# A change to a kernel

A Trainium2 kernel in Tile. Each change is traced through the code before it is run; then its result is given, and at the end why.

## The inputs

From the reference program:

~~~python
D_MODEL = 2048
BATCH = 1
SEQ = 256
DEPTH = 2
N_MIXERS = 2
N_SSD_LAYERS = (DEPTH + 1) // 2
N_DSA_LAYERS = DEPTH // 2
DN_ALPHA = (2.0 * DEPTH) ** 0.25
DN_BETA = (8.0 * DEPTH) ** -0.25
LN_EPS = 1e-5
RMS_EPS = 1e-6
SSD_EXPAND = 2
SSD_D_INNER = SSD_EXPAND * D_MODEL
SSD_HEAD_DIM = 64
SSD_N_HEADS = SSD_D_INNER // SSD_HEAD_DIM
SSD_N_GROUPS = 8
SSD_HEADS_PER_GROUP = SSD_N_HEADS // SSD_N_GROUPS
SSD_D_STATE = 128
SSD_D_CONV = 4
SSD_CHUNK = 256
SSD_CONV_DIM = SSD_D_INNER + 2 * SSD_N_GROUPS * SSD_D_STATE
SSD_IN_DIM = SSD_D_INNER + SSD_CONV_DIM + SSD_N_HEADS
SSD_NORM_GROUP = SSD_D_INNER // SSD_N_GROUPS
DSA_N_HEADS = 32
DSA_HEAD_DIM = 128
DSA_WIDTH = DSA_N_HEADS * DSA_HEAD_DIM
DSA_Q_RANK = 512
DSA_KV_RANK = 256
IDX_N_HEADS = 16
IDX_HEAD_DIM = 64
IDX_TOPK = 256
Q_BLOCK = 128
DSA_IN_DIM = DSA_Q_RANK + DSA_KV_RANK + IDX_HEAD_DIM + IDX_N_HEADS + DSA_WIDTH
kernel_name = 'hybrid_ssd_dsa_deepnorm'
~~~

The reference program's inputs, by name, type and shape:

~~~text
x: float32 [1, 256, 2048]
ssd_w_in: float32 [1, 2048, 10304]
ssd_conv_w: float32 [1, 4, 6144]
ssd_conv_b: float32 [1, 6144]
ssd_dt_bias: float32 [1, 64]
ssd_a_log: float32 [1, 64]
ssd_d_skip: float32 [1, 64]
ssd_norm_g: float32 [1, 4096]
ssd_w_out: float32 [1, 4096, 2048]
dsa_w_in: float32 [1, 2048, 4944]
dsa_q_norm_g: float32 [1, 512]
dsa_kv_norm_g: float32 [1, 256]
dsa_w_uq: float32 [1, 512, 4096]
dsa_w_uk: float32 [1, 32, 256, 128]
dsa_w_uv: float32 [1, 32, 256, 128]
dsa_w_idx_q: float32 [1, 512, 1024]
dsa_w_out: float32 [1, 4096, 2048]
ln_g: float32 [2, 2048]
ln_b: float32 [2, 2048]
~~~

## The kernel

This version passes the check below. Parts that the changes do not touch are left out, as marked.

~~~python
import math
from contextlib import ExitStack
import concourse.bass as bass
import concourse.tile as tile
from concourse import mybir
from concourse.masks import make_identity
from concourse._compat import with_exitstack
F32 = mybir.dt.float32
F32R = mybir.dt.float32r
I32 = mybir.dt.int32
U16 = mybir.dt.uint16
AF = mybir.ActivationFunctionType
ALU = mybir.AluOpType
PSUM = bass.MemoryType.PSUM
P = 128
T = 256
D = 2048
KT = D // P
NG = 8
NH1 = 64
NH2 = 32
NIX = 16
ALPHA = 4.0 ** 0.25
LN_EPS = 1e-5
RMS_EPS = 1e-6
ATT_SCALE = 128.0 ** -0.5
BIG = 1.5e38
GONE = -3.4e38
MAGIC = 1597463007.0
# ... lines 30 to 32 left out
PC_CONV = 0
PC_NORM = 240
PC_SKIP = 272
PC_LNG = 304
PC_LNB = 320
PC_QG = 336
PC_KVG = 340
PC_N = 342
RAW = 4
SPLIT = 4
DT_AT = 4
ON_ACT = 1
EARLY = 8
HELD = 6
LAST = 8
AHEAD = 2
MOVING, STILL, KEYS, TWO = range(4)
class Unit:
    def __init__(self, src, width, pe, use):
        self.src, self.width, self.pe, self.use = src, width, pe, use
class Stream:
    def __init__(self, nc, wraw, whi, wlo):
        self.nc, self.wraw, self.whi, self.wlo = nc, wraw, whi, wlo
        self.units, self.starts, self.active, self.behind = [], {}, [], []
        self.raws, self.parts, self.halfway = {}, {}, {}
        self.pos = self.ready = 0
        self.limit = 1 << 30
        self.homes = {}
        self.wide = 0
        self.extra = {}
    def add(self, src, width, pe, use):
        self.units.append(Unit(src, width, pe, use))
        return len(self.units) - 1
    def side(self, i, gen, behind=False):
        self.starts.setdefault(i, []).append((behind, gen))
    def load(self, i):
        if i < len(self.units):
            u = self.units[i]
            r = self.wraw.tile([P, 1024], F32, tag="raw", name=f"raw{i}")
            dst = r[:, :u.width]
            if len(u.src.shape) == 3:
                dst = dst.rearrange("p (b c) -> p b c", b=u.src.shape[1])
            self.nc.sync.dma_start(dst, u.src)
            self.raws[i] = r
    def convert_halves(self, i):
        r = self.raws.pop(i)
        h, l = self.parts[i] = self.places(i)
        for k in range(2):
            c = slice(k * 512, (k + 1) * 512)
            self.nc.scalar.activation(h[:, c], r[:, c], AF.Copy)
            self.nc.vector.tensor_sub(l[:, c], r[:, c], h[:, c].bitcast(F32))
        self.ready += 1
# ... lines 85 to 97 left out
    def places(self, i):
        u = self.units[i]
        if i in self.homes:
            pool, o = self.homes[i]
            t = [pool.tile([P, 1088], F32R, tag=k, name=f"{k}{i}") for k in ("hi", "lo")]
        else:
            o = 16 if u.use == STILL else 0
            t = [pool.tile([P, 1088], F32R, tag=k, name=f"{k}{i}")
                 for pool, k in ((self.whi, "hi"), (self.wlo, "lo"))]
# ... lines 107 to 111 left out
    def finish(self, i, eng):
        if i in self.halfway:
            eng.tensor_sub(*self.halfway.pop(i))
        self.load(i + RAW)
    def start(self, i):
        assert i == self.ready
        self.convert(i, None, later=True)
        self.ready += 1
    def convert_to(self, end, eng=None):
        while self.ready < min(end, self.limit):
            self.convert(self.ready, eng or self.nc.vector)
            self.ready += 1
    def run(self, end):
        while self.pos < end:
            i = self.pos
            self.convert_to(i + SPLIT)
            self.wide = self.extra.get(i, self.wide)
            self.units[i].pe(*self.parts.pop(i))
            for behind, (fn, *a) in self.starts.pop(i, []):
                (self.behind if behind else self.active).append(fn(*a))
            self.active = [g for g in self.active if next(g, self) is not self]
            self.behind = [g for g in self.behind if next(g, self) is not self]
            self.pos += 1
    def drain(self):
        for g in self.active + self.behind:
            for _ in g:
                pass
        self.active, self.behind = [], []
@with_exitstack
def trunk_kernel(ctx: ExitStack, tc: tile.TileContext, x, xt, w1, wdt, dtp, prm, wo1,
# ... lines 142 to 144 left out
    cpool = ctx.enter_context(tc.tile_pool(name="cpool", bufs=1))
    big = ctx.enter_context(tc.tile_pool(name="big", bufs=1))
    wraw = ctx.enter_context(tc.tile_pool(name="wraw", bufs=RAW))
    whi = ctx.enter_context(tc.tile_pool(name="whi", bufs=SPLIT))
    wlo = ctx.enter_context(tc.tile_pool(name="wlo", bufs=SPLIT))
    dram = ctx.enter_context(tc.tile_pool(name="dram", bufs=1, space=bass.MemoryType.DRAM))
    p_acc = ctx.enter_context(tc.tile_pool(name="p_acc", bufs=3, space=PSUM))
    p_y = ctx.enter_context(tc.tile_pool(name="p_y", bufs=2, space=PSUM))
    p_m = ctx.enter_context(tc.tile_pool(name="p_m", bufs=2, space=PSUM))
    p_s = ctx.enter_context(tc.tile_pool(name="p_s", bufs=1, space=PSUM))
    st = Stream(nc, wraw, whi, wlo)
    v = nc.vector
    def acc_tile(name):
        return p_acc.tile([P, 512], F32, tag="acc", name=name)
    def y_tile(name):
        return p_y.tile([P, 512], F32, tag="y", name=name)
    def m_tile(name):
        return p_m.tile([P, 512], F32, tag="m", name=name)
    def s_tile(name):
        return p_s.tile([P, 512], F32, tag="s", name=name)
    xT = big.tile([P, KT, 2 * T], F32R, tag="A", name="xT")
    scr = big.tile([P, 8192], F32, tag="C", name="scr")
    xr = scr[:, 0:4096].rearrange("p (k t) -> p k t", k=KT)
    w_dt = scr[:, 4096:5120].rearrange("p (k c) -> p k c", k=KT)
    par = cpool.tile([P, PC_N], F32, tag="par", name="par")
    convh = par[:, PC_CONV:PC_CONV + 240]
    dtb = cpool.tile([P, 2], F32, tag="dtb", name="dtb")
    ident = cpool.tile([P, P], F32, tag="ident", name="ident")
    make_identity(nc, ident)
    cmask = cpool.tile([P, 384], F32, tag="cmask", name="cmask")
# ... lines 175 to 178 left out
    yg = [big.tile([P, KT, 2 * T], F32R, tag="B", name="yg0"), None]
    def rsqrt(pool, dst, val, n, w, tag):
        t = pool.tile([n, w], F32, tag=tag, name=tag)
        v.tensor_scalar(dst.bitcast(I32), val.bitcast(I32), -0.5, MAGIC, op0=ALU.mult,
                        op1=ALU.add)
        for k in range(3):
            v.tensor_mul(t, dst, dst)
            v.scalar_tensor_tensor(t, t, -0.5, val, op0=ALU.mult, op1=ALU.mult)
            v.scalar_tensor_tensor(dst, t, 1.5, dst, op0=ALU.add, op1=ALU.mult)
# ... lines 188 to 200 left out
    def now(gen):
        for _ in gen:
            pass
    ssd = ExitStack()
    sp1 = ssd.enter_context(tc.tile_pool(name="sp1", bufs=1))
    sp2 = ssd.enter_context(tc.tile_pool(name="sp2", bufs=2))
    sp3 = ssd.enter_context(tc.tile_pool(name="sp3", bufs=3))
    selr = sp1.tile([P, 2, P], F32R, tag="selr", name="selr")
# ... lines 209 to 214 left out
    acs_d = dram.tile([NH1, T], F32, tag="acs_d", name="acs_d")
    dtk = sp1.tile([P, 2, NH1], F32, tag="dtk", name="dtk")
    ask = sp1.tile([P, 2, NH1], F32, tag="ask", name="ask")
    p_dt = y_tile("p_dt")
    def small(k, n=P):
        return scr[:, 5120 + P * k:5120 + P * k + n]
    def dt_steps():
# ... lines 222 to 251 left out
        st.wide = 16
# ... lines 253 to 262 left out
        yg[1] = big.tile([P, KT, 2 * T], F32R, tag="C", name="yg1")
        yield
    def stream_w(half, cell, name):
        def pe(h, l):
            if half == 0:
                cell["ps"] = acc_tile(name)
            ps, xs = cell["ps"], cell["x"][0]
            first, second = (1, 0) if half else (0, 1)
            n, st.wide = T + st.wide, 0
            for lo in (first, second):
                for k in range(8):
                    kt = half * 8 + k
                    last = half == 1 and lo == second and k == 7
                    wt = (l if lo else h)[:, k * P:(k + 1) * P]
                    for c in (range(1) if lo else range(2)):
                        nc.tensor.matmul(ps[:, 0:n], wt, xs[:, kt, c * T:c * T + n],
                                         start=(kt == 0 and not lo and c == 0),
# ... lines 280 to 282 left out
    def times_x(cell, ks, w, c, kt, first=False, last=False):
        for j, k in enumerate(ks):
            n, st.wide = T + st.wide, 0
            nc.tensor.matmul(cell["ps"][:, 0:n], w[:, k * P:(k + 1) * P],
                             xcell[0][:, kt + j, c * T:c * T + n], start=first and j == 0,
                             stop=last and j == len(ks) - 1, skip_group_check=True)
    def stream_both(q):
        def pe(h, l):
            for b, cell in enumerate(two):
                if q == 0:
                    cell["ps"] = acc_tile(f"acc_two{b}")
                ks = range(4 * b, 4 * b + 4)
                times_x(cell, ks, h, 0, 4 * q, first=q == 0)
                times_x(cell, ks, h, 1, 4 * q)
                times_x(cell, ks, l, 0, 4 * q)
        return pe
    def stream_rest(b):
        def pe(h, l):
            cell = two[b]
            if b == 0:
# ... lines 303 to 310 left out
                times_x(cell, (6, 7), l, 0, 14, last=True)
            else:
                times_x(cell, range(8), h, 0, 8)
                times_x(cell, range(8), h, 1, 8)
                times_x(cell, range(8), l, 0, 8, last=True)
        return pe
    G = [dict() for _ in range(NG)]
    MS = {}
    def conv_steps(g, kind, ci, cc, cell):
        ps = cell["ps"][:, 0:T]
        acc = sp3.tile([P, T], F32, tag="cacc", name=f"ca{cc}")
        def w(k):
            return convh[:, cc * 5 + k:cc * 5 + k + 1]
# ... lines 324 to 330 left out
        if kind == "x":
            dst = sp2.tile([P, T], F32, tag="xs", name=f"xs{g}_{ci}", bufs=12)
        else:
            dst = sp1.tile([P, T], F32, tag=kind, name=f"{kind}{g}")
# ... lines 335 to 339 left out
    def z_steps(g, ci, cell):
        ps = cell["ps"][:, 0:T]
        zs = sp2.tile([P, T], F32, tag="zs", name=f"zs{g}_{ci}", bufs=4)
        nc.scalar.activation(zs, ps, AF.Tanh, scale=0.5)
        yield
        v.scalar_tensor_tensor(zs, zs, 1.0, ps, op0=ALU.add, op1=ALU.mult)
        G[g][("z", ci)] = zs
        yield
    def cb_steps(g):
        pm = m_tile(f"cb{g}")
        b, c = G[g][("B", 0)], G[g][("C", 0)]
        nc.tensor.matmul(pm[:, 0:256], b[:, 0:P], c, start=True, stop=True)
        nc.tensor.matmul(pm[:, 256:384], b[:, P:T], c[:, P:T], start=True, stop=True)
        st.wide = 96
        yield
        cm = sp2.tile([P, 384], F32, tag="cbm", name=f"cbm{g}", bufs=1)
        v.tensor_mul(cm, pm[:, 0:384], cmask)
        G[g]["cbm"] = cm
        yield
    def abc_steps(g, c):
        h = g * 8 + 2 * c
        a = sp3.tile([P, 2, T], F32, tag="abc", name=f"abc{h}")
        nc.gpsimd.dma_start(a, acs_d[h:h + 2, :].rearrange("(o h) t -> o h t", o=1)
                            .broadcast_to([P, 2, T]))
        G[g][("abc", c)] = a
        yield
    def m_steps(g, c):
        a = G[g].pop(("abc", c))
        es = []
        for k in range(2):
            hh = g * 8 + 2 * c + k
            e = sp3.tile([P, 384], F32, tag="E", name=f"E{hh}")
            for s, o in ((0, 0), (1, 256)):
                src, dst = a[:, k, s * P:T], e[:, o:o + T - s * P]
                if k < ON_ACT:
                    nc.scalar.activation(dst, src, AF.Relu, scale=-1.0, bias=ask[:, s, hh:hh + 1])
                else:
                    v.tensor_scalar(dst, src, ask[:, s, hh:hh + 1], 0.0,
                                    op0=ALU.subtract, op1=ALU.min)
            es.append(e)
        yield
        for k, e in enumerate(es):
            nc.scalar.activation(e, e, AF.Exp, scale=-1.0 if k < ON_ACT else 1.0)
        yield
        ms = []
        for k, e in enumerate(es):
            hh = g * 8 + 2 * c + k
            m = sp2.tile([P, 384], F32, tag="M", name=f"M{hh}", bufs=4)
# ... lines 388 to 391 left out
    def xst_steps(g, half):
        xsT = sp2.tile([P, 2, 2, P], F32, tag="xsT", name=f"xsT{g}_{half}")
# ... lines 394 to 401 left out
        else:
            turned = sp2.tile([P, 1024], U16, tag="xtu", name=f"xtu{g}_{half}", bufs=1)
# ... lines 404 to 425 left out
    def y_steps(g, half):
        st.wide = 96
        py = y_tile(f"y{g}_{half}")
# ... lines 429 to 446 left out
        sqs = [sp2.tile([P, T], F32, tag="sq", name=f"sq{g}_{2 * half + c}", bufs=3)
# ... lines 448 to 459 left out
        if g < NG - 2:
            two = [sp1.tile([P, T], F32R, tag=f"sq{t}", name=f"sq{t}{g}") for t in "hl"]
# ... lines 462 to 469 left out
        if g < NG - 2:
            for t in two:
                nc.tensor.matmul(MS[b][:, 0:T], selr[:, k, :], t, start=(k == 0 and t is two[0]),
                                 stop=(k == 1 and t is two[1]))
        else:
            nc.tensor.matmul(MS[b][:, 0:T], sel[:, k, :], sq, start=(k == 0), stop=(k == 1))
            st.wide = 96 if k == 0 else 0
        yield
    def norm_steps(b):
        ms = sp1.tile([2, T], F32, tag="ms", name=f"msv{b}")
        nc.scalar.activation(ms, MS[b][0:2, 0:T], AF.Copy)
        md, rd = (dram.tile([2, T], F32, tag=t, name=f"{t}{b}") for t in ("ms_d", "rs_d"))
        nc.gpsimd.dma_start(md, ms)
        col = sp1.tile([P, 4], F32, tag="col", name=f"col{b}")
        rcl = sp1.tile([P, 4], F32, tag="rcl", name=f"rcl{b}")
# ... lines 485 to 491 left out
        rb = sp1.tile([P, 2, T], F32, tag="rb", name=f"rbs{b}")
# ... lines 493 to 497 left out
        for c in range(10):
# ... lines 499 to 505 left out
            if c < 8:
                g, cc = 2 * b + c // 4, 8 * b + c
                ft = fts[c] = sp3.tile([P, T], F32, tag="yf", name=f"yf{cc}")
# ... lines 509 to 521 left out
    for g in range(NG):
        for kind, n in (("B", 1), ("C", 1), ("x", 4), ("z", 4)):
            for ci in range(n):
                cell = {"x": xcell}
                if g == 0 and kind in "BC":
                    st.side(3, (conv_steps, g, kind, ci, 32 if kind == "B" else 40,
                                two[kind == "C"]))
                    continue
# ... lines 530 to 532 left out
                if kind == "z":
                    st.side(i, (z_steps, g, ci, cell))
                else:
                    cc = {"x": g * 4 + ci, "B": 32 + g, "C": 40 + g}[kind]
                    st.side(i, (conv_steps, g, kind, ci, cc, cell))
    n_ssd = len(st.units)
    def out_proj(arr, act, name, evac, lead, tail, hold):
        cells = [{} for _ in range(4)]
        def mm(n, kb, h, l, half, part=None, cols=(0, 512), first=0):
            c0, c1 = cols
            ps = cells[n]["ps"][half][:, c0:c1] if part is None else part
            for k in range(2):
                kk = kb * 2 + k
                a = act[kk // 16][:, kk % 16, :]
                ah = a[:, half * P:(half + 1) * P]
                al = a[:, T + half * P:T + (half + 1) * P]
                hs, ls = h[:, k * 512 + c0:k * 512 + c1], l[:, k * 512 + c0:k * 512 + c1]
                nc.tensor.matmul(ps, ah, hs, start=(kk == 2 * first), stop=False)
                nc.tensor.matmul(ps, ah, ls, start=False, stop=False)
                nc.tensor.matmul(ps, al, hs, start=False, stop=(kk == 31))
        held = []
        def unit(n, kb):
            def pe(h, l):
                if kb == 0:
                    mk = (acc_tile, y_tile)[n % 2]
                    cells[n]["ps"] = [mk(f"{name}{n}_{j}") for j in range(2)]
                mm(n, kb, h, l, 0)
                if n == 3 and kb >= 16 - hold:
                    held.append((n, kb, h, l))
                    if kb == 15:
                        tail(cells[n], held, mm)
                else:
                    mm(n, kb, h, l, 1)
            i = st.add(arr[n * 16 + kb], 1024, pe, MOVING)
            if kb == 15 and n < 3:
                for half in range(2):
                    st.side(i, (evac, n, half, cells[n]))
        for n in (0, 1):
            for kb in range(lead):
# ... lines 572 to 578 left out
    L = {}
    def residual(n, half, cell):
        cs = slice(n * 512, (n + 1) * 512)
        rr = L["r"][:, half, cs]
        v.scalar_tensor_tensor(rr, L["x"][:, half, cs], ALPHA, cell["ps"][half],
                               op0=ALU.mult, op1=ALU.add)
        for k in range(2):
            v.bn_stats(L["st"][:, half, 2 * n + k, :], rr[:, k * T:(k + 1) * T])
        yield
    out_proj(wo1, yg, "o1_", residual, 12, lambda *a: L["tail1"](*a), HELD)
    n_o1 = len(st.units)
    st.limit = n_o1 + AHEAD
    st.side(DT_AT, (dt_steps,))
    behind_turns = []
    for g in range(NG):
        u = 20 * g
        gap = 5 if g < 7 else 2
        inner = 0 < g < NG - 1
        st.side(u + (17 if inner else 13), (cb_steps, g))
        st.side(u + (13 if g == NG - 1 else 11), (xst_steps, g, 0))
        st.side(u + (19 if g == NG - 1 else 15), (xst_steps, g, 1))
        for c in range(4):
            st.side(max(u + 5 + gap * c, 9 + c), (abc_steps, g, c))
            st.side(u + max(13 + gap * c - 2 * (c == 3 and g < NG - 2), 17 + 2 * min(c, 1) if inner else 0),
                    (m_steps, g, c))
            if c % 2:
                behind_turns.append((u + 18 + max(gap * c, 2 * c) - 3 * (c == 3 and g < NG - 2), (y_steps, g, c // 2)))
        if g % 2:
            st.side(u + 18 + gap * 3 + 7, (norm_steps, g // 2), behind=g < NG - 1)
    for i, gen in behind_turns:
        st.side(i, gen)
    def load_x(a, b):
        nc.sync.dma_start(xr[:, a:b, :], xt[:, a:b, :])
    def split_x(a, b):
        nc.scalar.activation(xT[:, a:b, 0:T], xr[:, a:b, :], AF.Copy)
        v.tensor_sub(xT[:, a:b, T:2 * T], xr[:, a:b, :], xT[:, a:b, 0:T].bitcast(F32))
    def times_dt(a, b):
        for kt in range(a, b):
            for h in range(2):
                nc.tensor.matmul(p_dt[h * NH1:(h + 1) * NH1, 0:P], w_dt[:, kt, :],
                                 xr[:, kt, h * P:(h + 1) * P], start=(kt == 0),
                                 stop=(kt == KT - 1), skip_group_check=True)
# ... lines 621 to 623 left out
    def zeros(n):
        for _ in range(n):
            nc.tensor.matmul(p_y0[:, 0:256], zero[:, 0:P], zero[:, 0:256], start=True, stop=True)
# ... lines 627 to 653 left out
    st.wide = 16
    st.run(n_ssd + 27)
    ssd.close()
    st.wide = 64
    d1 = ctx.enter_context(tc.tile_pool(name="d1", bufs=1))
    between = ExitStack()
    wmore = between.enter_context(tc.tile_pool(name="wmore", bufs=6))
    for i in (-2, -1, 0, 1, 2, 3, 8, 9):
        st.homes[n_o1 + i] = wmore, 56
    rx = big.tile([P, 4, D], F32, tag="A", name="rx")
    L["r"], L["x"] = rx[:, 0:2, :], rx[:, 2:4, :]
    x1f = [rx[:, 2 + k, 0:512].rearrange("p (j t) -> p j t", j=4) for k in range(2)]
    L["st"] = d1.tile([P, 2, 8, 6], F32, tag="st", name="st1")
# ... lines 667 to 669 left out
    x1_d = dram.tile([P, 2, D], F32, tag="x1_d", name="x1_d")
    def ln_stats(half):
        mv, rs, ve, t = (d1.tile([P, k], F32, tag=f"{t}{half}", name=f"{t}{half}")
                         for t, k in (("mv", 2), ("rs", 1), ("ve", 1), ("t", 1)))
        v.bn_aggr(mv, L["st"][:, half].rearrange("p a b -> p (a b)"))
        v.tensor_scalar_add(ve, mv[:, 1:2], LN_EPS)
        return mv, rs, rsqrt1_steps(rs, ve, t)
    X1 = []
    def stream_tok(kb, width, cell, name, held=None):
        def mm(kb, h, l, half):
            ps = cell["ps"][half][:, 0:width]
            for k in range(2):
                kt = kb * 2 + k
                ah = X1[0][:, kt, half * P:(half + 1) * P]
                al = X1[0][:, kt, T + half * P:T + (half + 1) * P]
                hs, ls = (w[:, k * 512:(k + 1) * 512] if width == 512 else w[:, k, :]
                          for w in (h, l))
                nc.tensor.matmul(ps, ah, hs, start=(kt == 0), stop=False)
                nc.tensor.matmul(ps, ah, ls, start=False, stop=False)
                nc.tensor.matmul(ps, al, hs, start=False, stop=(kt == 15))
# ... lines 690 to 704 left out
    GT = {}
    def gate_steps(h, cell):
        ps, d2 = cell["ps"][:, 0:T], L["d2"]
        if h < 16:
            g = A["gates"][h]
        else:
            g = d2.tile([P, T], F32, tag="gate", name=f"gate{h}", bufs=7)
        nc.scalar.activation(g, ps, AF.Tanh, scale=0.5)
        yield
        v.scalar_tensor_tensor(g, g, 1.0, ps, op0=ALU.add, op1=ALU.mult)
        GT[h] = g
        yield
    def add_gate(h):
        cell = {"x": xcell}
        for half in range(2):
            i = st.add(wg[h * 2 + half], 1024, stream_w(half, cell, f"g{h}"), STILL)
        st.side(i, (gate_steps, h, cell))
    A = {}
    def split(dst, src):
        nc.gpsimd.tensor_copy(dst.rearrange("p (a t) -> p a t", a=2),
                              src.bitcast(U16).rearrange("p (t a) -> p a t", a=2))
    def join(dst, src, n):
        nc.gpsimd.tensor_copy(dst.bitcast(U16).rearrange("p k (t a) -> p a k t", a=2),
                              src.rearrange("p (a k t) -> p a k t", a=2, k=n))
    def lat_norm(cell, width, g0, nt, name, dst):
        bs = d1.tile([P, 2, 6], F32, tag=name + "b", name=name + "b")
        mv = d1.tile([P, 2, 2], F32, tag=name + "m", name=name + "m")
        ss = d1.tile([P, 2], F32, tag=name + "s", name=name + "s")
        rs = d1.tile([P, 2], F32, tag=name + "r", name=name + "r")
# ... lines 734 to 758 left out
        for half in range(2):
            join(whole[:, :, half * P:(half + 1) * P], turned[:, half * w:(half + 1) * w], nt)
        yield
        for kt in range(nt):
            gs = par[:, g0 + kt:g0 + kt + 1]
            hi, lo = A[dst][:, kt, 0:T], A[dst][:, kt, T:2 * T]
            nc.scalar.activation(hi, whole[:, kt, :], AF.Copy, scale=gs)
            v.scalar_tensor_tensor(lo, whole[:, kt, :], gs, hi.bitcast(F32),
                                   op0=ALU.mult, op1=ALU.subtract)
            yield
    def kidx_steps(cell):
        yield
        tok, kd = A["kv"], A["kd"]
        v.tensor_scalar_mul(A["wi"], tok[:, :, 320:336], 0.25 * 0.125)
        for k in range(2):
            v.tensor_copy(kd[:, :, k * 64:(k + 1) * 64], tok[:, :, 256:320])
        yield
        halves, turned = A["kdt"]
        split(halves, kd.rearrange("p h c -> p (h c)"))
        yield
        yield
        nc.sync.dma_start_transpose(turned.rearrange("p (k q) -> p k q", q=P), halves)
        for _ in range(3):
            yield
        join(A["kp"].rearrange("p (k t) -> p k t", k=2), turned, 2)
        yield
    cells = {"kv": {}, "q": {}}
    held = []
    for kb in range(8):
        i = st.add(wcq[kb], 1024, stream_tok(kb, 512, cells["q"], "qp",
                                             held if kb < EARLY else None), MOVING)
    st.side(i, (lat_norm, cells["q"], 512, PC_QG, 4, "q", "cqT"))
    for kb in range(8):
        i = st.add(wkv[kb], 672, stream_tok(kb, 336, cells["kv"], "kvp"), TWO)
    st.side(i, (lat_norm, cells["kv"], 256, PC_KVG, 2, "kv", "ckvT"))
    st.side(i, (kidx_steps, cells["kv"]))
    gates = iter(range(NH2))
    st.extra[len(st.units) + 1] = 96
    for _ in range(3):
        add_gate(next(gates))
    def idx_pe(q, cell):
        def pe(h, l):
            cell["ps"] = acc_tile(f"ix{q}")
            for k in range(2):
                ps = cell["ps"][:, k * T:(k + 1) * T]
                for kt in range(4):
                    o = (k * 4 + kt) * P
                    nc.tensor.matmul(ps, h[:, o:o + P], cqT[:, kt, 0:T], start=(kt == 0), stop=False)
                    nc.tensor.matmul(ps, h[:, o:o + P], cqT[:, kt, T:2 * T], start=False, stop=False)
                    nc.tensor.matmul(ps, l[:, o:o + P], cqT[:, kt, 0:T], start=False, stop=(kt == 3))
        return pe
    def idx_steps(q, cell):
        qx = A["qx"][:, q]
        nc.scalar.activation(qx.rearrange("p a b -> p (a b)"), cell["ps"], AF.Copy)
        yield
        yield
        kp = A["kp"]
        wi = A["wi"]
        sc = A["sc"]
        for k in range(2):
            c = 2 * q + k
            pj = y_tile(f"sa{c}"), m_tile(f"sb{c}")
            for a, w, b, n in ((P, T, 0, T), (0, P, T, P)):
                for j in range(2):
                    js = slice(64 * j, 64 * j + 64)
                    nc.tensor.matmul(pj[j][:, b:b + n], qx[js, k, a:w], kp[js, 0:n],
                                     start=True, stop=True, skip_group_check=True)
            yield
            for j in range(2):
                r = A["ra"][:, k, j * 384:(j + 1) * 384]
                nc.scalar.activation(r, pj[j][:, 0:384], AF.Relu)
            for j in range(2):
                r = A["ra"][:, k, j * 384:(j + 1) * 384]
                hd = 2 * c + j
                for a, b, n, h in ((128, 0, 256, 1), (0, 256, 128, 0)):
                    v.scalar_tensor_tensor(sc[:, a:a + n], r[:, b:b + n], wi[:, h, hd:hd + 1],
                                           sc[:, a:a + n], op0=ALU.mult, op1=ALU.add)
        yield
    def top_steps():
        sc = A["sc"]
        for k in range(8):
            for j, (a, b) in enumerate(((0, 128), (128, 384))):
                m8 = d2.tile([P, 8], F32, tag=f"m8{j}", name=f"m8_{k}_{j}")
                v.max(m8, sc[:, a:b])
                v.match_replace(sc[:, a:b], m8, sc[:, a:b], GONE)
            yield
        v.tensor_scalar(mb, sc, -3.2e38, -BIG, op0=ALU.is_gt, op1=ALU.mult)
        v.tensor_add(mb, mb, A["cb"])
        yield
    for q in range(4):
        cell = {}
        i = st.add(wix[q], 1024, idx_pe(q, cell), STILL)
        st.side(i, (idx_steps, q, cell))
    st.side(i + 5, (top_steps,), behind=True)
    for _ in range(5):
        add_gate(next(gates))
    PR = {}
    def pair_a(p):
        def pe(h, l):
            pk, pv = acc_tile(f"k{p}"), acc_tile(f"v{p}")
            for k in range(2):
                ps = pk[:, k * T:(k + 1) * T]
                for ct in range(2):
                    o = ct * 256 + k * P
                    nc.tensor.matmul(ps, h[:, 0, o:o + P], ckvT[:, ct, 0:T], start=(ct == 0), stop=False)
                    nc.tensor.matmul(ps, h[:, 0, o:o + P], ckvT[:, ct, T:2 * T], start=False, stop=False)
                    nc.tensor.matmul(ps, l[:, 0, o:o + P], ckvT[:, ct, 0:T], start=False, stop=(ct == 1))
            for s in range(2):
                ps = pv[:, s * T:(s + 1) * T]
                for ct in range(2):
                    o = ct * 256
                    ch = ckvT[:, ct, s * P:(s + 1) * P]
                    cl = ckvT[:, ct, T + s * P:T + (s + 1) * P]
                    nc.tensor.matmul(ps, ch, h[:, 1, o:o + T], start=(ct == 0), stop=False)
                    nc.tensor.matmul(ps, ch, l[:, 1, o:o + T], start=False, stop=False)
                    nc.tensor.matmul(ps, cl, h[:, 1, o:o + T], start=False, stop=(ct == 1))
            PR[p] = {"pk": pk, "pv": pv}
        return pe
    def pair_b(p):
        def pe(h, l):
            pq = s_tile(f"q{p}")
            for k in range(2):
                ps = pq[:, k * T:(k + 1) * T]
                for kt in range(4):
                    o = (k * 4 + kt) * P
                    nc.tensor.matmul(ps, h[:, o:o + P], cqT[:, kt, 0:T], start=(kt == 0), stop=False)
                    nc.tensor.matmul(ps, h[:, o:o + P], cqT[:, kt, T:2 * T], start=False, stop=False)
                    nc.tensor.matmul(ps, l[:, o:o + P], cqT[:, kt, 0:T], start=False, stop=(kt == 3))
            PR[p]["pq"] = pq
        return pe
    def evac_steps(p, names):
        for nm in names:
            ps = PR[p]["p" + nm]
            if nm == "v":
                hi, lo = (d2.tile([P, T], F32R, tag=f"hv{k}", name=f"hv{p}_{k}", bufs=3)
                          for k in range(2))
                t = d2.tile([P, T], F32, tag="hv2", name=f"hv{p}_2", bufs=3)
                nc.scalar.activation(hi, ps[:, 0:T], AF.Copy)
                nc.scalar.activation(t, ps[:, T:2 * T], AF.Copy)
                v.tensor_sub(lo, ps[:, 0:T], hi.bitcast(F32))
                PR[p]["v"] = hi, lo, t
                continue
            pp = ps.rearrange("p (k t) -> p k t", k=2)
            w = T if nm == "k" else P
            if nm == "q" and p == 0:
                d2.tile([P, 16], F32, tag="gap2", name="gap2", bufs=1)
            hi, lo = (d2.tile([P, 2, w], F32R, tag=f"h{nm}{k}", name=f"h{nm}{p}_{k}") for k in range(2))
            t = d2.tile([P, 2, P], F32, tag=f"h{nm}2", name=f"h{nm}{p}_2")
            nc.scalar.activation(hi, pp[:, :, T - w:T], AF.Copy)
            nc.scalar.activation(t, pp[:, :, 0:P], AF.Copy)
            v.tensor_sub(lo, pp[:, :, T - w:T], hi.bitcast(F32))
            PR[p][nm] = hi, lo, t
        yield
    def head_steps(h):
        p, k = divmod(h, 2)
        (qh, ql, q1), (kh, kl, k1) = ([a[:, k, :] for a in PR[p][nm]] for nm in "qk")
        vh, vl, v2 = (a[:, k * P:(k + 1) * P] for a in PR[p]["v"])
        pl = y_tile(f"lg{h}")
        nc.tensor.matmul(pl[:, 128:384], qh, kh, start=True, stop=False)
        nc.tensor.matmul(pl[:, 128:384], qh, kl, start=False, stop=False)
        nc.tensor.matmul(pl[:, 128:384], ql, kh, start=False, stop=True)
        nc.tensor.matmul(pl[:, 0:128], q1, k1, start=True, stop=True)
        yield
        lg = d2.tile([P, 384], F32, tag="lg", name=f"lgs{h}")
        mx = d2.tile([P, 2], F32, tag="mx", name=f"mx{h}")
        sm = d2.tile([P, 2], F32, tag="sm", name=f"sm{h}")
        rn = d2.tile([P, 2], F32, tag="rn", name=f"rn{h}")
        parts = ((0, 0, 128), (1, 128, 384))
        for j, a, b in parts:
            v.tensor_tensor_reduce(out=lg[:, a:b], in0=pl[:, a:b], in1=mb[:, a:b],
                                   scale=-ATT_SCALE, scalar=3.0e38, op0=ALU.add, op1=ALU.min,
                                   accum_out=mx[:, j:j + 1])
        yield
        for j, a, b in parts:
            nc.scalar.activation(lg[:, a:b], lg[:, a:b], AF.Exp, scale=-1.0,
                                 bias=mx[:, j:j + 1], accum_out=sm[:, j:j + 1])
        yield
        v.reciprocal(rn, sm)
        for j, a, b in parts:
            v.tensor_scalar(lg[:, a:b], lg[:, a:b], rn[:, j:j + 1], 0.5,
                            op0=ALU.mult, op1=ALU.mult)
        halves = cmask.bitcast(U16)
        turned = d2.tile([P, 768], U16, tag="ptu", name=f"ptu{h}", bufs=1)
        nc.gpsimd.tensor_copy(halves.rearrange("p (a t) -> p a t", a=2),
                              lg.bitcast(U16).rearrange("p (t a) -> p a t", a=2))
        nc.sync.dma_start_transpose(turned.rearrange("p (k t) -> p k t", k=6), halves)
        yield
        yield
        pt = d2.tile([P, 384], F32, tag="ptf", name=f"ptf{h}", bufs=1)
        nc.gpsimd.tensor_copy(pt.bitcast(U16).rearrange("p (t a) -> p a t", a=2),
                              turned.rearrange("p (a t) -> p a t", a=2))
        yield
        if h == 0:
            d2.tile([P, 48], F32, tag="gap3", name="gap3", bufs=1)
        ph, pl = (d2.tile([P, T], F32R, tag=f"prT{j}", name=f"prT{h}_{j}") for j in range(2))
        p2 = par[:, P * k:P * (k + 1)]
        nc.scalar.activation(ph, pt[:, 0:T], AF.Copy)
        nc.scalar.activation(p2, pt[:, T:384], AF.Copy)
        v.tensor_sub(pl, pt[:, 0:T], ph.bitcast(F32))
        yield
        yield
        po = m_tile(f"o{h}")
        nc.tensor.matmul(po[:, 0:T], vh, ph, start=True, stop=False)
        nc.tensor.matmul(po[:, 0:T], vh, pl, start=False, stop=False)
        nc.tensor.matmul(po[:, 0:T], vl, ph, start=False, stop=False)
        nc.tensor.matmul(po[:, P:T], v2, p2, start=False, stop=True)
        yield
        og = d2.tile([P, T], F32, tag="og", name=f"og{h}", bufs=1)
        v.tensor_mul(og, po[:, 0:T], GT.pop(h))
        if h == 0:
            OG.append(big.tile([P, KT, 2 * T], F32R, tag="A", name="og0"))
        if h == 16:
            OG.append(big.tile([P, KT, 2 * T], F32R, tag="C", name="og1"))
        dst = OG[h // 16][:, h % 16, :]
        yield
        nc.scalar.activation(dst[:, 0:T], og, AF.Copy)
        yield
        v.tensor_sub(dst[:, T:2 * T], og, dst[:, 0:T].bitcast(F32))
        yield
    OG = []
    left = NH2 - 8
    for p in range(NH2 // 2):
        src = wab[2 * p]
        i = st.add(wab[2 * p], 1024, pair_a(p), KEYS)
        st.side(i, (evac_steps, p, ("k", "v")))
        i = st.add(wab[2 * p + 1], 1024, pair_b(p), STILL)
        st.side(i, (evac_steps, p, ("q",)))
        if p == 0:
            st.extra[i + 1] = 64
        st.side(i + 3, (head_steps, 2 * p))
        st.side(i + 5, (head_steps, 2 * p + 1))
        n = (left * (p + 1)) // 16 - (left * p) // 16
        for _ in range(n):
            add_gate(next(gates))
    n_heads = len(st.units)
    def residual2(n, half, cell):
        cs = slice(n * 512, (n + 1) * 512)
        rr = L["r"][:, half, cs]
        v.scalar_tensor_tensor(rr, rr, ALPHA, cell["ps"][half], op0=ALU.mult, op1=ALU.add)
        for k in range(2):
            v.bn_stats(L["st"][:, half, 2 * n + k, :], rr[:, k * T:(k + 1) * T])
        yield
    out_proj(wo2, OG, "o2_", residual2, 13, lambda *a: L["tail2"](*a), LAST)
    pts = {}
    def normed(half, between=()):
        mv, rs, steps = ln_stats(half)
        for step in between:
            next(step, None)
            next(steps, None)
        now(steps)
        for step in between:
            now(step)
        nm = d1.tile([P, 1], F32, tag=f"nm{half}", name=f"nm{half}")
        on_act = ((2,), (1, 3))[half]
        for n in range(4):
            if n == on_act[0]:
                v.scalar_tensor_tensor(nm, mv[:, 0:1], -1.0, rs, op0=ALU.mult, op1=ALU.mult)
            s = L["r"][:, half, n * 512:(n + 1) * 512]
            if n in on_act:
                nc.scalar.activation(s, s, AF.Identity, scale=rs, bias=nm)
            else:
                v.tensor_scalar(s, s, mv[:, 0:1], rs, op0=ALU.subtract, op1=ALU.mult)
    def turn(half, q):
        pts[half, q] = pm = (m_tile, m_tile, s_tile, y_tile)[q](f"x1t{half}{q}")
        for j in range(4):
            kt = 4 * q + j
            nc.tensor.transpose(pm[:, j * P:(j + 1) * P], L["r"][:, half, kt * P:(kt + 1) * P],
                                ident)
    def put(half, q):
        t = x1f[q % 2]
        for j in range(4):
            kt = 4 * q + j
            gs, bs = (par[:, c + kt:c + kt + 1] for c in (PC_LNG, PC_LNB))
            nc.scalar.activation(t[:, j, :], pts[half, q][:, j * P:(j + 1) * P], AF.Identity,
                                 scale=gs, bias=bs)
        hi, lo = (X1[0][:, 4 * q:4 * q + 4, o + half * P:o + (half + 1) * P] for o in (0, T))
        if q < 2:
            v.tensor_copy(hi, t)
        else:
            nc.scalar.activation(hi, t, AF.Copy)
        yield
        v.tensor_sub(lo, t, hi.bitcast(F32))
    def tail1(cell, held, mm):
        st.start(n_o1 + 2)
        st.start(n_o1 + 3)
        now(residual(3, 0, cell))
        normed(0)
        X1.append(big.tile([P, KT, 2 * T], F32R, tag="B", name="x1T"))
        xcell[0] = X1[0]
        for a in held[:4]:
            mm(*a, 1)
        turn(0, 0)
        turn(0, 1)
        mm(*held[4], 1)
        turn(0, 2)
        turn(0, 3)
        mm(*held[5], 1)
        st.limit = n_o1 + EARLY
        st.finish(n_o1 + 2, v)
        st.finish(n_o1 + 3, v)
        now(put(0, 0))
        now(put(0, 1))
        st.convert_to(n_o1 + 5)
        now(residual(3, 1, cell))
        st.convert_to(n_o1 + 6)
        p2, p3 = put(0, 2), put(0, 3)
        def split():
            st.start(n_o1 + 6)
            st.start(n_o1 + 7)
            yield
            st.finish(n_o1 + 6, v)
        normed(1, (p2, p2, p3, p3, split()))
        st.finish(n_o1 + 7, v)
    def early(kb):
        if kb == 6:
            turn(1, 0)
            turn(1, 1)
            now(put(1, 0))
            now(put(1, 1))
        elif kb == 7:
            turn(1, 2)
            turn(1, 3)
            now(put(1, 2))
            now(put(1, 3))
            st.limit = n_o1 + EARLY + 2
            st.convert_to(st.limit)
    L.update(tail1=tail1, early=early)
    st.run(n_o1)
    st.drain()
    sC = big.tile([P, 8192], F32, tag="C", name="sC")
    o = [0]
    def area(*shape):
        n = math.prod(shape)
        t = sC[:, o[0]:o[0] + n]
        o[0] += n
        if len(shape) == 2:
            t = t.rearrange("p (a b) -> p a b", a=shape[0])
        elif len(shape) == 3:
            t = t.rearrange("p (a b c) -> p a b c", a=shape[0], b=shape[1])
        return t
    A.update(kv=area(2, 336), q=area(2, 512), wi=area(2, NIX), kd=area(2, P),
             kp=area(T), qx=area(4, 2, T), ra=area(2, 768), sc=area(384),
             cb=area(384))
    free = area(6, T)
    def places(t, n):
        u = t.bitcast(U16)
        return u[:, 0:2 * n], u[:, 2 * n:4 * n], t[:, 2 * n:3 * n]
    qx = A["qx"].rearrange("p q a t -> p (q a t)").bitcast(U16)
    A["qt"] = qx[:, 0:2048], qx[:, 2048:4096], A["q"].rearrange("p h (k t) -> p (h k) t", k=2)
    h, t, w = places(A["ra"].rearrange("p a b -> p (a b)"), 512)
    A["kvt"] = h, t, w.rearrange("p (k t) -> p k t", k=2)
    A["kdt"] = places(free[:, 3:6, :].rearrange("p a b -> p (a b)"), 256)[0:2]
    A["gates"] = ([free[:, k, :] for k in range(6)] + [A["qx"][:, k // 2, k % 2, :] for k in range(8)]
                  + [A["q"][:, 0, k * T:(k + 1) * T] for k in range(2)])
    nc.gpsimd.memset(A["cb"], 0.0)
    for a, w, b in ((0, 128, 0), (128, 256, 128)):
        nc.gpsimd.affine_select(out=A["cb"][:, a:a + w], in_=A["cb"][:, a:a + w],
                                pattern=[[-1, w]], compare_op=ALU.is_ge, fill=-BIG, base=b,
                                channel_multiplier=1)
    nc.gpsimd.tensor_copy(A["sc"], A["cb"])
    st.run(n_o1 + EARLY)
    nc.gpsimd.dma_start(x1_d, L["r"])
    st.run(n_o1 + EARLY + 2)
    between.close()
    lat = ctx.enter_context(tc.tile_pool(name="lat", bufs=1))
    lat.tile([P, 56], F32, tag="gap0", name="gap0")
    cqT = lat.tile([P, 4, 2 * T], F32R, tag="cqT", name="cqT")
    lat.tile([P, 16], F32, tag="gap1", name="gap1")
    ckvT = lat.tile([P, 2, 2 * T], F32R, tag="ckvT", name="ckvT")
    A.update(ckvT=ckvT, cqT=cqT)
    mb = lat.tile([P, 384], F32, tag="mb", name="mb")
    heads = ExitStack()
    d2 = L["d2"] = heads.enter_context(tc.tile_pool(name="d2", bufs=2))
    def x1_steps():
        for n in range(4):
            cs = slice(n * 512, (n + 1) * 512)
            gb = [d2.tile([P, 512], F32, tag=t, name=f"gb{n}_{t}") for t in ("hk0", "hk1")]
            for k in range(2):
                nc.gpsimd.dma_start(gb[k], lnr[k:k + 1, cs].broadcast_to([P, 512]))
            yield
            for op, w in ((v.tensor_mul, gb[0]), (v.tensor_add, gb[1])):
                for half in range(2):
                    r = L["r"][:, half, cs]
                    yield
                    op(r, r, w)
    def last(cell, held, mm):
        r, sts = L["r"], L["st"]
        def mean(half):
            mv, rs, ve, t = (d1.tile([P, k], F32, tag=f"{a}{half}", name=f"{a}{half}")
                             for a, k in (("mv", 2), ("rs", 1), ("ve", 1), ("t", 1)))
            v.bn_aggr(mv, sts[:, half].rearrange("p a b -> p (a b)"))
            v.tensor_scalar_add(ve, mv[:, 1:2], LN_EPS)
            return mv, rs, rsqrt1_steps(rs, ve, t)
        def cut(half, n):
            cs = slice(n * 512, (n + 1) * 512)
            return r[:, half, cs], gbf[:, 0, cs], gbf[:, 1, cs]
        def center(half, n, mv):
            s, g, _ = cut(half, n)
            v.scalar_tensor_tensor(s, s, mv[:, 0:1], g, op0=ALU.subtract, op1=ALU.mult)
        def scale(half, n, rs):
            s, _, b = cut(half, n)
            v.scalar_tensor_tensor(s, s, rs, b, op0=ALU.mult, op1=ALU.add)
            cs = slice(n * 512, (n + 1) * 512)
            nc.sync.dma_start(out[half * P:(half + 1) * P, cs], s)
        def normed2(half):
            mv, rs, steps = mean(half)
            for n in range(4):
                next(steps, None)
                next(steps, None)
                center(half, n, mv)
            now(steps)
            for n in range(4):
                scale(half, n, rs)
        def normed2b():
            mv, rs, steps = mean(1)
            neg = cmask[:, P:2 * P]
            nc.scalar.activation(neg, nident, AF.Copy, scale=mv[:, 0:1])
            for n in range(3):
                for t in turned[n]:
                    nc.tensor.matmul(sums[n], turned[3], t, start=t is turned[n][0], stop=False)
            for t in c3a:
                nc.tensor.matmul(sums[3][:, 0:T], turned[3], t, start=t is c3a[0], stop=False,
                                 skip_group_check=True)
            nc.tensor.matmul(sums[3][:, T:2 * T], ident, c3b, start=False, stop=False,
                             skip_group_check=True)
            for n in range(4):
                nc.tensor.matmul(sums[n], neg, cut(1, n)[1], start=False, stop=True,
                                 skip_group_check=n == 3)
            now(steps)
            for n in range(4):
                s, _, b = cut(1, n)
# ... lines 1190 to 1207 left out
        c3a = [wturn.tile([P, T], F32R, tag=f"c3a{k}", name=f"c3a{k}") for k in "hl"]
# ... lines 1209 to 1213 left out
        c3b = wturn.tile([P, T], F32, tag="c3b", name="c3b")
# ... lines 1215 to 1219 left out
    fin = big.tile([P, 4, D], F32, tag="B", name="fin")
    L["r"], gbf = fin[:, 0:2, :], fin[:, 2:4, :]
    nc.gpsimd.dma_start(fin[:, 0:2, :], x1_d)
    st.side(n_heads + 13, (x1_steps,))
    nc.gpsimd.dma_start(gbf, lnr[2:4, :].rearrange("(o h) t -> o h t", o=1).broadcast_to([P, 2, D]))
    st.run(n_heads + 40)
    heads.close()
    wmore = ctx.enter_context(tc.tile_pool(name="wlast", bufs=4))
    for i in range(len(st.units) - 4, len(st.units)):
        st.homes[i] = wmore, 0
    wturn = ctx.enter_context(tc.tile_pool(name="wturn", bufs=1))
    turned = [[cqT[:, n, :], (cqT[:, 3, :], ckvT[:, 0, :], ckvT[:, 1, :])[n]]
              for n in range(3)] + [wturn.tile([P, P], F32R, tag="idr", name="idr")]
    def turned_steps():
        nc.scalar.activation(turned[3], ident, AF.Copy)
        for n in range(3):
            s, g = L["r"][:, 1, n * 512:(n + 1) * 512], gbf[:, 0, n * 512:(n + 1) * 512]
            v.tensor_mul(s, s, g)
            yield
            nc.scalar.activation(turned[n][0], s, AF.Copy)
            yield
            v.tensor_sub(turned[n][1], s, turned[n][0].bitcast(F32))
            yield
    st.side(len(st.units) - 14, (turned_steps,))
    st.run(len(st.units))
    st.drain()
def _arrays(i):
    import numpy as np
    def blocks(w, cols):
        k, n = w.shape
        w = w.reshape(k // 256, 2, P, n // cols, cols).transpose(3, 0, 2, 1, 4)
        return w.reshape(-1, P, 2 * cols)
    def columns(w):
        n = w.shape[1]
        return w.reshape(2, 8, P, n // P, P).transpose(3, 0, 2, 1, 4).reshape(-1, P, 1024)
    def chan(a):
        a = a.reshape((-1, P) + a.shape[1:])
        return np.swapaxes(a, 0, 1).reshape(P, -1)
# ... lines 1258 to 1270 left out
    def pairs(w, nk):
        return w.reshape(nk, P, 16, 256).transpose(2, 1, 0, 3)
# ... lines 1273 to 1292 left out
def kernel(**inputs):
# ... lines 1294 to 1300 left out
    for name, a in _arrays({k: _np.asarray(a) for k, a in inputs.items()}).items():
        a = _np.ascontiguousarray(a)
        arrays[f"in_{name}_dram"] = a
        args.append(nc.dram_tensor(f"in_{name}_dram", a.shape, _mybir.dt.from_np(a.dtype), kind="ExternalInput").ap())
    args.append(nc.dram_tensor("out_0_dram", (T, D), _mybir.dt.float32, kind="ExternalOutput").ap())
# ... lines 1306 to 1310 left out
~~~

## The check

Each version is built for the chip and then run in the instruction-level simulator with its race detector on. The run must end, and the outputs must be finite and agree with the reference within bounds. A version can fail by a data race, a semaphore race, a deadlock, NaN or inf, wrong values, a read of memory that it has not written, or a refusal by the build. The simulator fills memory that was never written with NaN and refuses most reads of bytes that still belong to an earlier tile. Tile gives a tile its slot at its first write; tiles of one tag take their slots in the order in which the code first writes them, while other ready work may be reordered; a deadlock over slots is found when the kernel is built.

## Change 1, to the kernel above

~~~diff
--- before.py
+++ after.py
@@ -956,7 +956,8 @@
         nc.scalar.activation(p2, pt[:, T:384], AF.Copy)
         v.tensor_sub(pl, pt[:, 0:T], ph.bitcast(F32))
         yield
-        yield
+        if k:
+            yield
         po = m_tile(f"o{h}")
         nc.tensor.matmul(po[:, 0:T], vh, ph, start=True, stop=False)
         nc.tensor.matmul(po[:, 0:T], vh, pl, start=False, stop=False)
@@ -985,8 +986,8 @@
         st.side(i, (evac_steps, p, ("q",)))
         if p == 0:
             st.extra[i + 1] = 64
-        st.side(i + 3, (head_steps, 2 * p))
-        st.side(i + 5, (head_steps, 2 * p + 1))
+        for k in range(2):
+            st.side(i + (3 if p % 2 else 4) + 2 * k, (head_steps, 2 * p + k))
         n = (left * (p + 1)) // 16 - (left * p) // 16
         for _ in range(n):
             add_gate(next(gates))
~~~

### Trace

1. Hunk 1 (`head_steps`): the second `yield` before `po = m_tile(...)` now runs only for `k = 1`, so even heads issue everything from `po` on one unit earlier. It touches tags m, og, hv, prT, `p2` in `par`, and `GT`/`OG`. Hunk 2: starts become `i + (3 if p % 2 else 4) + 2*k`. Odd pairs keep 3 and 5; even pairs get 4 and 6. It also touches lg, ptu, ptf, hk, hq and y.

2. Start units. `n` alternates 1, 2, so pair 2m takes 4 units and pair 2m+1 takes 6. Counting from the first pair unit, pair 2m has a=10m, i=10m+1; pair 2m+1 has a=10m+4, i=10m+5. Old starts were 10m + 4, 6, 8, 10; new are 10m + 5, 7, 8, 10. Call these heads a, b, c, d. For start s: logits s, reduce s+1, exp s+2, split and transpose s+3, join s+5, `ph`/`p2`/`pl` s+6, `po` s+7 (k=0) or s+8, `og` s+8 or s+9, its last read s+10 or s+11.

3. Can `p2 = par[:, P*k:P*(k+1)]` be overwritten before its read? It is one fixed tile, so code order decides the value. Offsets to 10m: a writes 11, reads 12; c writes 14, reads 15; b writes 13, reads 15; d writes 16, reads 18; the next b writes 23. Each read precedes the next same-k write.

4. `halves = cmask.bitcast(U16)` is also shared. Each head writes it and issues its transpose in one segment: b at 10, c at 11. Split c must wait for b's transpose to finish reading, a WAR dependency Tile tracks. All transposes stay on `nc.sync`, so no second crossbar stream appears.

5. ptu has `bufs=1`. b first writes it at 10 and joins at 12; c first writes at 11. Code order is now inverted: c's transpose needs a slot freed by a later join. Does that close a cycle? Join b needs only b's transpose and the ptf slot, whose earlier reader is head a at 11. On GpSimd, split c ahead of join b waits, of b's work, only for b's transpose. Nothing in join b needs c's transpose, so c's DMA is held and then proceeds.

6. og has `bufs=1`. a: written 13, last read 15. b: written 16, read 17 and 18. c: written 16, read 17 and 18. c's `v.tensor_mul(og, ...)` needs b's final `v.tensor_sub(dst[:, T:2*T], ...)`, two units later on the same engine. That subtraction depends on b's og and b's ACT copy, nothing of c. It is other ready work and may pass the held multiply. d writes at 19.

7. hv has `bufs=3`. Pair 2m+3 first writes at 10m+14; pair 2m's last reader is b's `po` at 10m+15. Before, it was at 14 and ran ahead of the newly started evac. So the evac waits on `po` b. That needs prT and `p2` of b (unit 13), an m slot (previous d read at 9) and earlier PE work; the pair_b matmuls of unit 15 need a pq slot read at 11. None needs the blocked hv. The held `pv` occupies one acc slot, but b does not wait on later acc tiles. No cycle. Pair 2m+4 at 20 follows d's `po` at 18.

8. Remaining rings. prT, 2: d at 16 follows b's read at 15. m, 2: `po` b and c both at 15, read at 16, d at 18. ptf, 1: b read at 13 before c's write in that unit, as b is older in `active`. lg, 2: c at 9 after a's read at 8; d at 11 after b's at 10. y: b and c at 7 and 8, read one unit later. hk/hq: the next same-slot pair at 10m+10 follows b at 7.

9. Does `GT.pop(h)` find its gate? Gate 30 is sided at 77 and stored at 78; head 30 starts at 78 and pops at 86. Gate ring of 7: gate 23 at 53 needs gate 16; head 16 starts at 45, pops at 53, and precedes the newly started gate. Gate 25 at 59 follows head 18's multiply at 56.

10. End: head 29 ends at 88, head 31 at 91. The first 26 output units have kb up to 12, heads up to 25, finished by 78. `heads.close()` comes after unit 120. `mb` is ready before the later first reduce. Tag first-use order and tile sizes are unchanged. `convert` is left out, but the change does not alter the unit list it serves.

11. Weighing: the riskiest accesses are the three inverted slot waits (ptu, og, hv), where deadlock would appear at build. Every wait points from a later head or pair to an earlier head, so they form no cycle; `po` b depending only on b's own `ph`, `pl`, `p2` and earlier tiles closes the worst one. Values and operands are unchanged. The forecast is a pass, with deadlock the main remaining risk.

Verdict before the run: it passes the check (chance of passing: 80 in 100).

### Result

The version deadlocked.

~~~text
DeadlockException: Deadlock detected!
Tile og2_10008 (needed by I-10009, InstTensorTensor from kernel.py::968) is waiting for a slot of tag 'og' of pool 'd2' (bufs=1); all of that tag's slots are held by og1_10006.
Tile raw284_10025 (needed by I-10026, InstDMACopy from kernel.py::75) is waiting for a slot of tag 'raw' of pool 'wraw' (bufs=4); all of that tag's slots are held by raw280_9826, raw281_9873, raw282_9924, raw283_9979.
If the tiles on a line above must be live at the same time, raise bufs= for their tag or give some of them another tag.
  line 1307, in kernel: with _tile.TileContext(nc) as tc:
~~~

## Trying a fix

The first line says that I-10009, the multiply into `og2`, waits for the only slot of tag `og`, held by `og1`. Head 1 starts at unit 7 and multiplies at 16; head 2 starts at 8 and, without its second `yield`, also multiplies at 16. Head 1's copy and subtraction, which free `og1`, come at 17 and 18. Step 6 saw this wait but expected that subtraction to pass the multiply. The second line fits a held Vector queue: `raw284` needs `raw280`, whose conversion at unit 17 likely subtracts there too. Hunk 1, with hunk 2's starts, set it off. Each head must finish with `og` before the next multiply is issued. Delaying head 2 to 18 would put its last read at 20, past head 3's multiply at 19; a second buffer needs unprinted space.

~~~diff
--- before.py
+++ after.py
@@ -972,7 +972,5 @@
             OG.append(big.tile([P, KT, 2 * T], F32R, tag="C", name="og1"))
         dst = OG[h // 16][:, h % 16, :]
-        yield
         nc.scalar.activation(dst[:, 0:T], og, AF.Copy)
-        yield
         v.tensor_sub(dst[:, T:2 * T], og, dst[:, 0:T].bitcast(F32))
         yield
~~~

Multiply, copy and subtraction now stand in one step, so head 1 has issued every use of `og1` before head 2 writes `og2`. No memory is added. `OG` tiles are first written one unit earlier; head 16 does so at 53, after head 15's last read of `sC` at 49. The inverted waits of ptu and hv remain, but their releases sit on other queues and neither is in the message. A similar wait hidden later is the main risk. Chance of passing: 85 in 100.

The patched version passed the check.

The pass confirms that finishing each head's use of `og` before the next multiply is issued removes the deadlock; the patched version was not run on a chip. It cures the fault and keeps both hunks. It gives up the spread of multiply, copy and subtraction over three units, for all heads. That `raw280`'s conversion subtracts on Vector remains a guess at left-out lines.

## Why change 1 failed

The rule comes from the one slot of the tag: a tile's last reads should be issued before the next tile's first write, where both share an engine's order. Before the change, starts of 4, 6, 8 and 10 with equal yields put each last read in the unit of the next multiply, older generator first, or two units ahead of it.

On a chip. The build stops while the instructions are being ordered, so no program exists and nothing reaches a chip.

The trace in hindsight. Step 6 reached the fault and dismissed it. It placed the write of b's og and of c's in unit 16 and the last reads in 17 and 18, all correctly, then assumed of the subtraction: "It is other ready work and may pass the held multiply." That subtraction stands behind the multiply in the code: it reads `dst` after an ACT copy issued in unit 17, and it shares `v` with the multiply. Permission for ready work to be reordered is no guarantee that a held instruction is passed.

Step 11 repeats the error: "Every wait points from a later head or pair to an earlier head, so they form no cycle" leaves out the likely edge of engine order, which runs from the earlier multiply to the later subtraction.

Step 10 is off by one, without harm: `st.run(n_heads + 40)` ends with unit 119, so `heads.close()` comes before unit 120.

The inversions of ptu and hv in steps 5 and 7 are real counts, but there the releasing reader is on another engine than the held write. The patched version keeps both inversions and passed.

To carry over. When generator start units or yields change, compare for each tag the unit and order of a tile's first write with the last read of the tile that holds its slot: with one buffer, the tile before it. If the write is issued first and that read is on the same engine, or waits for work behind the held write, expect that the build may find a deadlock rather than trust reordering.
